# Start-up of the hybrid trunk kernel: tensor-engine warm-up matmuls, input loads moved to a second DMA queue with x in one SBUF tile, and finer splitting of the first weight pieces

A Trainium2 kernel in Tile, reviewed for correctness before it was run.

## The reference

~~~python
import math
import jax, jax.numpy as jnp
from jax import lax
import numpy as np
D_MODEL = 1024
BATCH = 1
SEQ = 256
DEPTH = 2
GRID_W = 64
NA_HEADS = 8
NA_HEAD_DIM = 64
NA_WIDTH = NA_HEADS * NA_HEAD_DIM
NA_KH = 8
NA_KW = 16
NA_QB = 16
NA_KB = NA_QB + NA_KW
NA_NCB = GRID_W // NA_QB
HY_WIDTH = D_MODEL - NA_WIDTH
D_MIX = NA_WIDTH + HY_WIDTH
SHORT_CONV = 3
FILTER_EMB = 33
FILTER_ORDER = 64
DECAY_TARGET = 1e-2
FAST_DECAY_PCT = 0.3
SLOW_DECAY_PCT = 1.5
MAX_DECAY = math.log(DECAY_TARGET) / FAST_DECAY_PCT
MIN_DECAY = math.log(DECAY_TARGET) / SLOW_DECAY_PCT
D_FF = 2816
PLE_DIM = 256
EPS = 1e-6
kernel_name = 'hybrid_na_hyena_macaron_block'
def _rms(x):
    xf = x.astype(jnp.float32)
    return (xf * lax.rsqrt(jnp.mean(xf * xf, axis=-1, keepdims=True) + EPS)).astype(x.dtype)
def rmsnorm(x, g):
    return _rms(x) * g
def swiglu(h, w_gate, w_up, w_down):
    return (jax.nn.silu(h @ w_gate) * (h @ w_up)) @ w_down
def neighbourhood_attention(q, k, v, rpb):
    B, L, H, dh = q.shape
    rows = L // GRID_W
    kh = min(NA_KH, rows)
    nk = kh * NA_KB
    r = jnp.arange(rows)
    row_start = jnp.clip(r - kh // 2, 0, rows - kh)
    key_rows = row_start[:, None] + jnp.arange(kh)[None, :]
    qcol = jnp.arange(NA_NCB)[:, None] * NA_QB + jnp.arange(NA_QB)[None, :]
    band_c0 = jnp.clip(jnp.arange(NA_NCB) * NA_QB - NA_KW // 2, 0, GRID_W - NA_KB)
    key_cols = band_c0[:, None] + jnp.arange(NA_KB)[None, :]
    key_idx = (key_rows[:, None, :, None] * GRID_W + key_cols[None, :, None, :]).reshape(rows, NA_NCB, nk)
    kg = k[:, key_idx]
    vg = v[:, key_idx]
    qb = q.reshape(B, rows, NA_NCB, NA_QB, H, dh)
    s = jnp.einsum('brjqhd,brjkhd->bhrjqk', qb, kg).astype(jnp.float32) * (dh ** -0.5)
    krow = jnp.broadcast_to(key_rows[:, :, None], (rows, kh, NA_KB)).reshape(rows, nk)
    kcol = jnp.broadcast_to(key_cols[:, None, :], (NA_NCB, kh, NA_KB)).reshape(NA_NCB, nk)
    dr = krow - r[:, None]
    dc = kcol[:, None, :] - qcol[:, :, None]
    qcs = jnp.clip(qcol - NA_KW // 2, 0, GRID_W - NA_KW)
    mask = (kcol[:, None, :] >= qcs[..., None]) & (kcol[:, None, :] < qcs[..., None] + NA_KW)
    dr_idx = (dr + NA_KH - 1)[:, None, None, :]
    dc_idx = jnp.clip(dc + NA_KW - 1, 0, 2 * NA_KW - 2)[None]
    bias = rpb[:, dr_idx, dc_idx].astype(jnp.float32)
    s = jnp.where(mask[None, None, None], s + bias[None], -jnp.inf)
    prob = jax.nn.softmax(s, axis=-1).astype(vg.dtype)
    o = jnp.einsum('bhrjqk,brjkhd->brjqhd', prob, vg)
    return o.reshape(B, L, H * dh)
def short_conv(u, w, b):
    up = jnp.pad(u, ((0, 0), (1, 1), (0, 0)))
    return up[:, :-2] * w[0] + up[:, 1:-1] * w[1] + up[:, 2:] * w[2] + b
def implicit_filter(L, w_f1, b_f1, w_f2, b_f2, w_f3, b_f3, w_f4, freq):
    bands = (FILTER_EMB - 1) // 2
    t = jnp.linspace(0.0, 1.0, L, dtype=jnp.float32)[:, None]
    w = 2.0 * math.pi * jnp.arange(L, dtype=jnp.float32)[:, None] / L
    f = jnp.linspace(1e-4, bands - 1, bands, dtype=jnp.float32)[None, :]
    z = jnp.concatenate([t, jnp.cos(f * w), -jnp.sin(f * w)], axis=-1)
    h = jnp.sin(freq * (z @ w_f1 + b_f1))
    h = jnp.sin(freq * (h @ w_f2 + b_f2))
    h = jnp.sin(freq * (h @ w_f3 + b_f3))
    h = (h @ w_f4).astype(jnp.float32)
    deltas = jnp.abs(jnp.linspace(MIN_DECAY, MAX_DECAY, HY_WIDTH, dtype=jnp.float32))
    decay = jnp.exp(-t * deltas[None, :])
    h = h.reshape(L, 2, HY_WIDTH) * decay[:, None, :]
    h_fwd, h_bwd = h[:, 0], h[:, 1]
    k = jnp.concatenate([h_fwd[:1] + h_bwd[:1], h_fwd[1:], jnp.zeros((1, HY_WIDTH), jnp.float32),
                         h_bwd[1:][::-1]], axis=0)
    return k / jnp.sum(jnp.abs(k), axis=0, keepdims=True)
def long_conv(u, k, bias):
    L = u.shape[1]
    n = 2 * L
    u_f = jnp.fft.rfft(u.astype(jnp.float32), n=n, axis=1)
    k_f = jnp.fft.rfft(k, n=n, axis=0)
    y = jnp.fft.irfft(u_f * k_f[None], n=n, axis=1)[:, :L]
    return y.astype(u.dtype) + u * bias
def setup_inputs(seed: int = 0) -> dict:
    key = jax.random.key(seed)
    ks = iter(jax.random.split(key, 40))
    def nrm(shape, scale):
        return jax.random.normal(next(ks), shape, jnp.float32) * scale
    def gain(shape):
        return 1.0 + nrm(shape, 0.02)
    D = DEPTH
    return {
        'x': nrm((BATCH, SEQ, D_MODEL), 1.0),
        'p': nrm((DEPTH, BATCH, SEQ, PLE_DIM), 1.0),
        'g_ffa': gain((D, D_MODEL)),
        'w_ffa_gate': nrm((D, D_MODEL, D_FF), D_MODEL ** -0.5),
        'w_ffa_up': nrm((D, D_MODEL, D_FF), D_MODEL ** -0.5),
        'w_ffa_down': nrm((D, D_FF, D_MODEL), D_FF ** -0.5),
        'g_mix': gain((D, D_MODEL)),
        'w_in': nrm((D, D_MODEL, 3 * NA_WIDTH + 3 * HY_WIDTH), D_MODEL ** -0.5),
        'na_rpb': nrm((D, NA_HEADS, 2 * NA_KH - 1, 2 * NA_KW - 1), 0.02),
        'w_sc': nrm((D, SHORT_CONV, 3 * HY_WIDTH), SHORT_CONV ** -0.5),
        'b_sc': nrm((D, 3 * HY_WIDTH), 0.02),
        'w_f1': nrm((D, FILTER_EMB, FILTER_ORDER), FILTER_EMB ** -0.5),
        'b_f1': nrm((D, FILTER_ORDER), 0.02),
        'w_f2': nrm((D, FILTER_ORDER, FILTER_ORDER), FILTER_ORDER ** -0.5),
        'b_f2': nrm((D, FILTER_ORDER), 0.02),
        'w_f3': nrm((D, FILTER_ORDER, FILTER_ORDER), FILTER_ORDER ** -0.5),
        'b_f3': nrm((D, FILTER_ORDER), 0.02),
        'w_f4': nrm((D, FILTER_ORDER, 2 * HY_WIDTH), FILTER_ORDER ** -0.5),
        'filt_freq': gain((D, FILTER_ORDER)),
        'hy_bias': nrm((D, HY_WIDTH), 1.0),
        'g_out': gain((D, D_MIX)),
        'w_out': nrm((D, D_MIX, D_MODEL), D_MIX ** -0.5),
        'g_ffb': gain((D, D_MODEL)),
        'w_ffb_gate': nrm((D, D_MODEL, D_FF), D_MODEL ** -0.5),
        'w_ffb_up': nrm((D, D_MODEL, D_FF), D_MODEL ** -0.5),
        'w_ffb_down': nrm((D, D_FF, D_MODEL), D_FF ** -0.5),
        'g_ple': gain((D, D_MODEL)),
        'w_ple_gate': nrm((D, D_MODEL, D_MODEL), D_MODEL ** -0.5),
        'w_ple_proj': nrm((D, PLE_DIM, D_MODEL), PLE_DIM ** -0.5),
        'g_final': gain((D_MODEL,)),
    }
def reference(x, p, g_ffa, w_ffa_gate, w_ffa_up, w_ffa_down, g_mix, w_in, na_rpb, w_sc, b_sc,
              w_f1, b_f1, w_f2, b_f2, w_f3, b_f3, w_f4, filt_freq, hy_bias, g_out, w_out,
              g_ffb, w_ffb_gate, w_ffb_up, w_ffb_down, g_ple, w_ple_gate, w_ple_proj, g_final):
    B, L, _ = x.shape
    for i in range(DEPTH):
        x = x + 0.5 * swiglu(rmsnorm(x, g_ffa[i]), w_ffa_gate[i], w_ffa_up[i], w_ffa_down[i])
        u = rmsnorm(x, g_mix[i]) @ w_in[i]
        q, k, v, hy = jnp.split(u, [NA_WIDTH, 2 * NA_WIDTH, 3 * NA_WIDTH], axis=-1)
        hs = (B, L, NA_HEADS, NA_HEAD_DIM)
        y_na = neighbourhood_attention(q.reshape(hs), k.reshape(hs), v.reshape(hs), na_rpb[i])
        hy = short_conv(hy, w_sc[i], b_sc[i])
        x0, x1, hv = jnp.split(hy, 3, axis=-1)
        filt = implicit_filter(L, w_f1[i], b_f1[i], w_f2[i], b_f2[i], w_f3[i], b_f3[i], w_f4[i], filt_freq[i])
        y_hy = x0 * long_conv(hv * x1, filt, hy_bias[i])
        y = jnp.concatenate([_rms(y_na), _rms(y_hy)], axis=-1) * g_out[i]
        x = x + y @ w_out[i]
        x = x + 0.5 * swiglu(rmsnorm(x, g_ffb[i]), w_ffb_gate[i], w_ffb_up[i], w_ffb_down[i])
        x = x + jax.nn.sigmoid(rmsnorm(x, g_ple[i]) @ w_ple_gate[i]) * (p[i] @ w_ple_proj[i])
    return rmsnorm(x, g_final)
_drawn_inputs = setup_inputs
def setup_inputs(seed=0):
    import zlib
    import numpy as np
    out = dict(_drawn_inputs(seed))
    spreads = {}
    factors = {'g_ffa': 3.857,
     'na_rpb': 5.227,
     'b_f1': 8.0,
     'b_f2': 8.0,
     'b_f3': 8.0,
     'filt_freq': 8.0,
     'g_out': 9.646,
     'g_ffb': 7.36,
     'g_ple': 64.0,
     'g_final': 8.604}
    for name, (base, spread) in spreads.items():
        noise = np.random.default_rng([zlib.crc32(name.encode()), seed]).standard_normal(out[name].shape)
        drawn = base * np.exp(spread * noise) if base else spread * noise
        out[name] = __import__('jax').numpy.asarray(drawn.astype(out[name].dtype))
    for name, factor in factors.items():
        out[name] = (out[name] * factor).astype(out[name].dtype)
    return out
~~~

## The kernel before

This version passed the check below.

Parts that the change does not touch are left out, as marked.

~~~python
import math
from contextlib import ExitStack
import numpy as np
import concourse.bass as bass
import concourse.tile as tile
from concourse import mybir
from concourse.masks import make_identity
from concourse._compat import with_exitstack
F32 = mybir.dt.float32
F32R = mybir.dt.float32r
I32 = mybir.dt.int32
AF = mybir.ActivationFunctionType
ALU = mybir.AluOpType
AX = mybir.AxisListType
P = 128
T = 256
D = 1024
DEPTH = 2
KD = D // P
DFF = 2816
NF = DFF // P
NH = 8
HY = 512
EPS = 1e-6
HALF = 8
GROUP = 24
E = mybir.EngineType
ORDERED = {E.PE,E.Activation}
TICK = 3
NEWEST = True
EV = 1
FR = 4
STAT_F = 8
STAT_M = 6
STAT_P = 2
STAT_NA = 1
STAT_HY = 4
FILTER0 = 24
PLE_EV = 1
WBUFS = 6
DEBUG = []
SPREAD_AT = 7
SPREAD_F = 10
FILTER = 10
LAG = 0
ORDER = "g0 q0 g1 s0 q1 g2 t0 s1 g3 q2 t1 p0 u0 q3 f0 s2 f1 p1 s3 t2 x0 x1 t3 i0 p2 p3 i1 i2 i3"
MIXER = [(t[0], int(t[1])) for t in ORDER.split()]
DOWN = [(c, k) for ks in (range(16), range(16, NF)) for c in range(2) for k in ks]
DOWN += [(c, k) for c in range(2, KD) for k in range(NF)]
C_FFA, C_MIX, C_OUT, C_FFB, C_PLE = 0, 8, 16, 24, 32
C_SC, C_BSC, C_HYB, C_BF, C_FREQ = 40, 76, 88, 92, 95
NCOL = 96
PIECES = 2 * NF + 2 * 11 + 12 + 4 + 4 + 1
INV2PI = float(np.float32(1.0 / (2.0 * math.pi)))
MAGIC = 12582912.0
C1 = 6.28125
C2 = float(np.float32(round((2.0 * math.pi - C1) * 2**20) / 2**20))
C3 = float(np.float32(2.0 * math.pi - C1 - C2))
PI_LO = 3.1415925
@with_exitstack
def hybrid_trunk(ctx: ExitStack, tc: tile.TileContext, w, xT, pT, rpb, small, gfin, wf, zT, dft, idft, decay, out):
    nc = tc.nc
    V, S, G, PE = nc.vector, nc.scalar, nc.gpsimd, nc.tensor
    cp = ctx.enter_context(tc.tile_pool(name="const", bufs=1))
    rawp = ctx.enter_context(tc.tile_pool(name="raw", bufs=3))
    whp = ctx.enter_context(tc.tile_pool(name="wh", bufs=WBUFS))
    wlp = ctx.enter_context(tc.tile_pool(name="wl", bufs=WBUFS))
    k2 = ctx.enter_context(tc.tile_pool(name="k2", bufs=38))
    k1 = ctx.enter_context(tc.tile_pool(name="k1", bufs=15))
    sp = ctx.enter_context(tc.tile_pool(name="small", bufs=8))
    bp = ctx.enter_context(tc.tile_pool(name="bias", bufs=4))
    psp = ctx.enter_context(tc.tile_pool(name="ps", bufs=8, space=bass.MemoryType.PSUM))
# ... lines 73 to 78 left out
    def bank():
        return psp.tile([P, 512], F32, tag="ps", name=nm("ps"))
    def t2(dt=F32, s="t"):
        return k2.tile([P, 512], dt, tag="k2", name=nm(s))
    def t1(dt=F32, s="s"):
        return k1.tile([P, T], dt, tag="k1", name=nm(s))
# ... lines 85 to 92 left out
    class Fiber:
        def __init__(self, gen):
            self.gen, self.done = gen, False
        def step(self):
            if not self.done:
                try:
                    next(self.gen)
                except StopIteration:
                    self.done = True
        def finish(self):
            n = 0
            while not self.done:
                if self in Pace.live and not Pace.inside:
                    tick()
                else:
                    self.step()
                n += 1
                assert n < 1000
            if n > 1 and DEBUG: DEBUG.append((n, self.gen.__qualname__, Pace.total))
    def spawn(gen, first=False):
        fb = Fiber(gen)
        Pace.live.insert(0 if first else len(Pace.live), fb)
        return fb
    def tick():
        if not Pace.inside:
            Pace.inside = True
            for fb in list(Pace.live[::-1] if NEWEST else Pace.live):
                fb.step()
            Pace.live[:] = [fb for fb in Pace.live if not fb.done]
            Pace.inside = False
    def drain():
        while Pace.live:
            tick()
    def rest(n):
        for _ in range(n):
            yield
    def mm3(o, lh, ll, rh, rl, start, stop):
        PE.matmul(o, lh, rh, start=start, stop=False)
        PE.matmul(o, lh, rl, start=False, stop=False)
        PE.matmul(o, ll, rh, start=False, stop=stop)
        paced(o.free_size() // T if hasattr(o, "free_size") else o.shape[-1] // T)
    def paced(n=1):
        if not Pace.inside:
            Pace.total += 1
            Pace.count += n
            while Pace.count >= TICK:
                Pace.count -= TICK
                tick()
    class Wide:
        later = []
        @classmethod
        def mm(cls, b, lh, ll, r, start, stop, last):
            PE.matmul(b, lh, r, start=start, stop=False)
            cls.later.append((b[:, T:], ll, r[:, :T], stop))
            if last or len(cls.later) == GROUP:
                cls.flush()
            paced()
        @classmethod
        def flush(cls):
            for o, ll, rh, stop in cls.later:
                PE.matmul(o, ll, rh, start=False, stop=stop)
            cls.later.clear()
    def summed(dst, b):
        S.copy(dst, b[:, T:])
        yield
        yield
        V.tensor_add(dst, dst, b[:, :T])
    def split(src, h, l):
        S.copy(h, src)
        V.tensor_sub(l, src, f(h))
    sm = cp.tile([P, DEPTH * NCOL], F32, name="sm")
    x = [cp.tile([P, T], F32, name=f"x{c}") for c in range(KD)]
    def col(i, c):
        return sm[:, i * NCOL + c : i * NCOL + c + 1]
    onesf = cp.tile([P, P], F32, name="onesf")
    V.memset(onesf, 1.0)
    ones = cp.tile([P, P], F32R, name="ones")
    V.tensor_copy(ones, onesf)
    warm = sp.tile([P, 2], F32, tag="warm", name="warm")
    S.activation(warm, onesf[:, 0:2], AF.Silu)
    ident = cp.tile([P, P], F32, name="ident")
    make_identity(nc, ident)
    rb = cp.tile([P, T], F32, name="rb")
    acc = cp.tile([P, T], F32, name="acc")
    dft_h = cp.tile([P, 3, T], F32R, name="dft_h")
    dft_l = cp.tile([P, 3, T], F32R, name="dft_l")
    idft_h = cp.tile([P, 4, T], F32R, name="idft_h")
    idft_l = cp.tile([P, 4, T], F32R, name="idft_l")
    spec = [cp.tile([P, 512], F32, name=f"spec{m}") for m in range(4)]
    class Stream:
        loaded = 0
        parted = 0
        used = 0
        raws = {}
        ready = {}
    def load():
        n = Stream.loaded
        if n >= DEPTH * PIECES:
            return
        raw = rawp.tile([P, 16, P], F32, tag="raw", name=nm("raw"))
        src = w[n].rearrange("p (a b) -> p a b", b=P)
        if n == 0:
            nc.sync.dma_start(sm, small)
            for q in range(4):
                nc.sync.dma_start(raw[:, 4 * q : 4 * q + 4], src[:, 4 * q : 4 * q + 4])
                nc.sync.dma_start(x[q], xT[q])
        elif n == 1:
            for q in range(2):
                nc.sync.dma_start(x[4 + 2 * q], xT[4 + 2 * q])
                nc.sync.dma_start(raw[:, q * HALF : (q + 1) * HALF], src[:, q * HALF : (q + 1) * HALF])
                nc.sync.dma_start(x[5 + 2 * q], xT[5 + 2 * q])
        else:
            nc.sync.dma_start(raw, src)
        Stream.raws[n] = raw
        Stream.loaded += 1
    def part(steps=1):
        n = Stream.parted
        Stream.parted += 1
        while Stream.loaded < min(n // 2 + 2, DEPTH * PIECES):
            load()
        raw = Stream.raws[n // 2]
        h = whp.tile([P, HALF, P], F32R, tag="wh", name=nm("wh"))
        l = wlp.tile([P, HALF, P], F32R, tag="wl", name=nm("wl"))
        fb = Fiber(None)
        Stream.ready[n] = (h, l, fb)
        def go():
            k = HALF // steps
            for a in range(0, HALF, k):
                src = raw[:, n % 2 * HALF + a : n % 2 * HALF + a + k]
                S.copy(h[:, a : a + k], src)
                yield
                V.tensor_sub(l[:, a : a + k], src, f(h[:, a : a + k]))
            if n % 2:
                Stream.raws.pop(n // 2)
                load()
        fb.gen = go()
        return fb
    def half():
        n = Stream.used
        Stream.used += 1
        h, l, fb = Stream.ready.pop(n)
        fb.finish()
        refill(n - LAG)
        return h, l
    def refill(done):
        while Stream.parted < min(done + WBUFS, 2 * DEPTH * PIECES):
            Pace.live.insert(0, part())
    class Tiles:
        def __init__(self):
            self.at, self.cur = 0, None
        def next(self):
            if self.at % HALF == 0:
                self.cur = half()
            h, l = self.cur
            j = self.at % HALF
            self.at += 1
            return h[:, j], l[:, j]
# ... lines 250 to 262 left out
    class Squares:
        def __init__(self, ac, n, join=True):
            self.ac, self.n, self.join, self.seen, self.parts = ac, n, join, 0, []
        def add(self, src):
            self.seen += 1
            q = self.ac if self.seen == 1 else t1(s="q")
            S.activation(q, src, AF.Square)
            last = self.seen == self.n
            if self.seen > 1 and (self.join or not last):
                G.tensor_add(self.ac, self.ac, q)
            if last:
                self.parts.extend([self.ac] if self.join else [self.ac, q])
    class Norm:
        sq = None
    def new_norm(join=True):
        Norm.sq = Squares(acc, KD, join)
    def prep(i, cg, c, hl):
        g = col(i, cg + c)
# ... lines 281 to 291 left out
    def rsqrt(v, n=2):
        def tmp(dt=F32):
            return sp.tile([P, 2], dt, tag="rt", name=nm("rt"), bufs=12)[:, :n]
# ... lines 295 to 298 left out
        y = y.bitcast(F32)
        cols = [slice(tt, tt + 1) for tt in range(n)]
        for it in range(3):
            r, o = tmp(), tmp()
# ... lines 303 to 307 left out
    class Rstd:
# ... lines 309 to 311 left out
        def go(self, parts, n, behind, at):
            while not all(fb.done for fb in behind):
                yield
            yield from rest(at)
            pc = bank()
            for tt in range(2):
                for j, a in enumerate(parts):
                    PE.matmul(
                        pc[:, tt : tt + 1],
                        a[:, tt * P : (tt + 1) * P],
# ... lines 322 to 325 left out
            v = sp.tile([P, 2], F32, tag="v", name=nm("v"))
# ... lines 327 to 330 left out
            rh = sp.tile([P, 2], F32R, tag="rh", name=nm("rh"))
            rl = sp.tile([P, 2], F32, tag="rl", name=nm("rl"))
# ... lines 333 to 335 left out
            for tt in range(2):
                ts = slice(tt * P, (tt + 1) * P)
                V.tensor_scalar(dh[:, ts], ident, f(rh[:, tt : tt + 1]), None, op0=ALU.mult)
                S.activation(dl[:, ts], ident, AF.Copy, scale=rl[:, tt : tt + 1])
            yield from rest(self.spread)
            ps = bank()[:, :T]
            PE.matmul(ps, ones, dh, start=True, stop=False)
            PE.matmul(ps, ones, dl, start=False, stop=True)
            S.copy(self.dst, ps)
            self.ready = True
        def wait(self):
            while not self.ready:
# ... lines 348 to 354 left out
    def product(o, ws, xs):
        for c in range(KD):
            wh, wl = ws.next()
            xh, xl = xs[c]
            mm3(o, wh, wl, xh, xl, c == 0, c == KD - 1)
    def product2(b, ws, xs, last):
        for c in range(KD):
            wh, wl = ws.next()
            Wide.mm(b, wh, wl, xs.both(c), c == 0, c == KD - 1, last and c == KD - 1)
    def ffn(i, cg_next, i_next):
        act = []
# ... lines 366 to 392 left out
        def start(gate, up):
            hl = t2(F32R, "act")
            act.append((hl, spawn(gated(gate, up, hl))))
        heads = [bank() for _ in range(4)]
        for c in range(KD):
            for j, b in enumerate(heads):
                wh, wl = ws.next()
                Wide.mm(b, wh, wl, xs.both(c), c == 0, c == KD - 1, c % 2 and j == len(heads) - 1)
        heads = [taken(b) for b in heads]
        start(*heads[:2])
        start(*heads[2:])
        for ff in range(2, NF):
            pair = [bank(), bank()]
            for j, b in enumerate(pair):
                product2(b, ws, xs, j)
# ... lines 408 to 419 left out
        for c, k in DOWN:
            if k == 0:
                out[c] = bank()
            wh, wl = ws.next()
            hl, fb = act[k]
            fb.finish()
            Wide.mm(out[c], wh, wl, hl, k == 0, k == NF - 1, k in (15, NF - 1))
            if k == NF - 1:
                onward(i_next, cg_next, c, half_step(c, out.pop(c)))
    def stacked(src, h):
        S.copy(h, src)
        yield from rest(2)
        V.tensor_sub(h[64:], src[64:], f(h[64:]))
    def filter_steps(i):
        go = lambda: rest(FILTER)
        zr, r = t1(), t2()
        nc.sync.dma_start(zr, zT)
        nc.sync.dma_start(r[:, : 3 * P], wf[i, :, : 3 * P])
        yield from rest(FILTER0)
        h = t1(F32R)
# ... lines 440 to 443 left out
        for n in range(3):
            ps = bank()[:, :T]
            PE.matmul(ps, wh[:, n * P : (n + 1) * P], h, start=True, stop=False)
            PE.matmul(ps, wl[:, n * P : (n + 1) * P], h, start=False, stop=True)
            yield from rest(FR)
            a = t1()
# ... lines 450 to 463 left out
            if n == 0 and i == 0:
                fr = t2()
                nc.sync.dma_start(v2(fr), dft.rearrange("a p f -> p a f"))
            if n == 1 and i == 0:
                yield
# ... lines 469 to 471 left out
            if n == 1:
                w4r, dec = [], []
                for d in range(2):
                    r = t2()
                    nc.sync.dma_start(r, wf[i, :, 3 * P + 512 * d : 3 * P + 512 * (d + 1)])
                    w4r.append(r)
                    r = t2(s="dec")
                    nc.sync.dma_start(r, decay[d])
                    dec.append(r)
            yield from rest(FR + 4)
# ... lines 482 to 489 left out
        for tt in range(2):
            for d in range(2):
                ps = bank()
                PE.matmul(ps, h[:, tt * P : (tt + 1) * P], w4[d][0], start=True, stop=False)
                PE.matmul(ps, h[:, tt * P : (tt + 1) * P], w4[d][1], start=False, stop=True)
                yield from rest(FR)
                q = t2()
# ... lines 497 to 501 left out
        parts = []
        total = bank()
        for tt in range(2):
            o, b = halves[2 * tt : 2 * tt + 2]
# ... lines 506 to 523 left out
            yield from rest(FR + 2)
            PE.matmul(total, ones, mh, start=tt == 0, stop=False)
            PE.matmul(total, ones, ml, start=False, stop=tt == 1)
        rn = t2()
        yield
        V.reciprocal(rn, total)
        for m in range(2):
            both = []
            for tt in range(2):
                ps = bank()
                cs = slice(m * P, (m + 1) * P)
                mm3(ps, dft_h[:, tt, cs], dft_l[:, tt, cs], *parts[tt][2 * m : 2 * m + 2], True, True)
                yield from rest(FR)
                q = t2()
# ... lines 538 to 543 left out
        if i == 0:
            for m in range(2):
                r = t2()
                nc.sync.dma_start(v2(r), idft[2 * m : 2 * m + 2].rearrange("m p t -> p m t"))
                yield from rest(FR)
                split(v2(r), idft_h[:, 2 * m : 2 * m + 2], idft_l[:, 2 * m : 2 * m + 2])
    def mixer(i):
        xs = Inputs()
        ws = Tiles()
        def columns(between=None):
            b = bank()
            product(b[:, :T], ws, xs)
            if between:
# ... lines 557 to 615 left out
        class Head:
            def __init__(self, pair, par):
                self.par = par
                self.bias = bp.tile([P, 2, T], F32, tag="bias", name=nm("bias"))
# ... lines 620 to 628 left out
            def softmax(self, b):
# ... lines 630 to 633 left out
                mx = sp.tile([P, 2], F32, tag="mx", name=nm("mx"))
                V.tensor_reduce(mx, v2(s), axis=AX.X, op=ALU.max, negate=True)
                yield from rest(2)
                su = sp.tile([P, 2], F32, tag="su", name=nm("su"))
                for tt in range(2):
                    cs = slice(tt * T, (tt + 1) * T)
                    S.activation(e[:, cs], s[:, cs], AF.Exp, bias=mx[:, tt : tt + 1], accum_out=su[:, tt : tt + 1])
                yield from rest(2)
                ri = sp.tile([P, 2], F32, tag="ri", name=nm("ri"))
                V.reciprocal(ri, su)
                yield
                for tt in range(2):
                    cs = slice(tt * T, (tt + 1) * T)
                    S.activation(e[:, cs], e[:, cs], AF.Copy, scale=ri[:, tt : tt + 1])
            def turn(self):
                self.fb.finish()
                b = bank()
                for kt in range(2):
                    for tt in range(2):
                        PE.transpose(
                            b[:, kt * T + tt * P : kt * T + (tt + 1) * P],
                            self.e[:, tt * T + kt * P : tt * T + (kt + 1) * P],
                            ident,
                        )
                self.h, self.l = t2(F32R), t2(F32R)
                self.fb = spawn(self.parts(b), True)
            def parts(self, b):
                S.copy(self.h, b)
# ... lines 662 to 664 left out
        nsq, hsq = Squares(t1(s="nacc"), 4), Squares(t1(s="hacc"), 4)
        def head_norm(src, sq, ch, hl):
            g = col(i, C_OUT + ch)
            S.activation(hl[:, :T], src, AF.Copy, scale=g)
            sq.add(src)
            yield
            V.scalar_tensor_tensor(hl[:, T:], src, g, f(hl[:, :T]), op0=ALU.mult, op1=ALU.subtract)
        def attend(pair, hs):
            vfb.finish()
            ps = bank()[:, :T]
            n = 0
            for h in hs:
                h.fb.finish()
                for kt in range(2):
                    cs = slice((pair % 2) * 256 + h.par * P, (pair % 2) * 256 + (h.par + 1) * P)
                    ks = slice(kt * T, (kt + 1) * T)
                    a, b = vh[kt][pair // 2][:, cs], vl[kt][pair // 2][:, cs]
                    mm3(ps, a, b, h.h[:, ks], h.l[:, ks], n == 0, n == 3)
                    n += 1
# ... lines 684 to 726 left out
        def u_turned():
            for tt in range(2):
                b = bank()
                for c in range(4):
                    u[c][1].finish()
                    PE.transpose(b[:, c * P : (c + 1) * P], u[c][0][:, tt::2], ident)
                h, l = t2(F32R), t2(F32R)
                def go(b=b, h=h, l=l):
# ... lines 735 to 758 left out
        def forward(a):
            ps = []
            for m in (a, 2 + a):
                b = bank()
                for tt in range(2):
                    at, cs = tt * (1 + a), slice(m // 2 * P, (m // 2 + 1) * P)
                    uT[tt][2].finish()
                    mm3(b, dft_h[:, at, cs], dft_l[:, at, cs], *uT[tt][:2], tt == 0, tt == 1)
                ps.append(b)
            sfb.append(spawn(spectral(a, ps)))
        added = {}
        def project(m, parts):
            bs = [bank(), bank()]
            for q in range(2):
                h, l = half()
                for k in range(2):
                    hl, fb = parts[2 * q + k]
                    fb.finish()
                    for tt in range(2):
                        ts = slice(tt * P, (tt + 1) * P)
                        low = slice(T + tt * P, T + (tt + 1) * P)
                        mm3(bs[tt], hl[:, ts], hl[:, low], wide(h, k), wide(l, k), q == k == 0, q == k == 1)
            return bs
        def first(m, bs, st):
            yield from rest(EV)
            while st.r is None:
# ... lines 785 to 788 left out
        class Turned:
# ... lines 790 to 792 left out
            def go(self, m, bs, st, behind):
                yield from rest(EV)
                while st.r is None or not behind.done:
                    yield
                for tt in range(2):
                    t = added[m, tt]
                    V.scalar_tensor_tensor(t, bs[tt], st.r[:, tt : tt + 1], t, op0=ALU.mult, op1=ALU.add)
                yield from rest(2)
                self.banks = [bank(), bank()]
                for c in range(4):
                    for tt in range(2):
                        o = c % 2 * T + tt * P
                        t = added[m, tt][:, c * P : (c + 1) * P]
                        PE.transpose(self.banks[c // 2][:, o : o + P], t, ident)
            def add(self, c):
                while self.banks is None:
# ... lines 809 to 818 left out
        def backward(c):
            for fb in sfb:
                fb.finish()
            ps = bank()[:, :T]
            for n, m in enumerate((0, 2, 1, 3)):
                cs = slice(c * P, (c + 1) * P)
                mm3(ps, yf[m][0][:, cs], yf[m][1][:, cs], idft_h[:, m], idft_l[:, m], n == 0, n == 3)
            hl = t2(F32R, "y")
            yhy.append((hl, spawn(back(c, ps, hl))))
        vfb = spawn(values())
        qs, hs = {}, {}
        for kind, j in MIXER:
            if kind == "g":
                gated(j, columns())
            elif kind == "q":
                qs[j] = QK(columns())
            elif kind == "x":
                outer(2 * j, columns())
            elif kind == "s":
                hs[j] = scores(j, qs.pop(j))
            elif kind == "t":
                turn(hs[j])
            elif kind == "p":
                attend(j, hs.pop(j))
                if len(yna) == 4:
                    na = Rstd(None, nsq.parts, HY, [fb for _, fb in yna], STAT_NA)
            elif kind == "u":
                u_turned()
            elif kind == "f":
                forward(j)
            elif kind == "i":
                backward(j)
                if len(yhy) == 4:
                    hy = Rstd(None, hsq.parts, HY, [fb for _, fb in yhy], STAT_HY)
        behind = [spawn(first(m, project(m, yna), na)) for m in range(2)]
        new_norm()
        for m in range(2):
# ... lines 856 to 858 left out
    def ple_input(i):
        pr = t2()
        nc.sync.dma_start(v2(pr), pT[i].rearrange("(a p) t -> p a t", p=P))
        ph, pl = t2(F32R), t2(F32R)
        def go():
# ... lines 864 to 866 left out
    def ple(i, given):
# ... lines 868 to 872 left out
        pps = []
        for c in range(0, KD, 2):
            b = bank()
            for j in range(2):
                for k in range(2):
                    wh, wl = wp.next()
                    ks = slice(k * T, (k + 1) * T)
                    mm3(b[:, j * T : (j + 1) * T], wh, wl, ph[:, ks], pl[:, ks], k == 0, k == 1)
            t = t2()
# ... lines 882 to 899 left out
        new_norm()
        for c in range(KD):
            ps = bank()[:, :T]
            product(ps, ws, xs)
            onward(i + 1, C_FFA, c, update(c, ps))
    def ple_last(i, given):
# ... lines 906 to 910 left out
        for m in range(2):
            nc.sync.dma_start(gf[m], gfin[:, m * 512 : (m + 1) * 512])
        pps = {}
        for m in range(2):
            h, l = half()
            bs = [bank(), bank()]
            for k in range(2):
                for tt in range(2):
                    ts = slice(k * T + tt * P, k * T + (tt + 1) * P)
                    mm3(bs[tt], ph[:, ts], pl[:, ts], wide(h, k), wide(l, k), k == 0, k == 1)
            for tt in range(2):
# ... lines 922 to 925 left out
                pps[m, tt] = t, spawn(keep())
        for c in range(KD):
            xs.both(c)
        xt = {(m, tt): bank() for m in range(2) for tt in range(2)}
        for m, tt in xt:
            for c in range(4):
                PE.transpose(xt[m, tt][:, c * P : (c + 1) * P], x[4 * m + c][:, tt * P : (tt + 1) * P], ident)
        sums = {}
        def update(m, tt, ps, cs):
            yield from rest(PLE_EV)
            while rs.r is None:
                yield
            n = cs.stop - cs.start
            s, y, q = t2()[:, :n], t2(s="yo")[:, :n], t2()[:, :n]
            S.activation(s, ps, AF.Sigmoid, scale=rs.r[:, tt : tt + 1])
            yield
            t, fb = pps[m, tt]
            fb.finish()
            V.tensor_mul(s, s, t[:, cs])
            V.tensor_add(s, s, xt[m, tt][:, cs])
            yield
            su = sp.tile([P, 1], F32, tag="su1", name=nm("su1"), bufs=2)
            S.activation(q, s, AF.Square, accum_out=su)
            V.tensor_mul(y, s, gf[m][:, cs])
            before, ys = sums.get(tt, (EPS, []))
            v = sp.tile([P, 1], F32, tag="v1", name=nm("v1"), bufs=5)
            V.tensor_scalar(v, su, 1.0 / D, before, op0=ALU.mult, op1=ALU.add)
            sums[tt] = v, ys + [(m, cs, y)]
        def ended(tt, behind):
            for fb in behind:
                while not fb.done:
                    yield
            v, ys = sums[tt]
            r = rsqrt(v, 1)
            for j, (m, cs, y) in enumerate(ys):
                if j % 2:
                    S.activation(y, y, AF.Copy, scale=r)
                else:
                    V.tensor_scalar(y, y, r, None, op0=ALU.mult)
                at = slice(m * 512 + cs.start, m * 512 + cs.stop)
                nc.sync.dma_start(out[tt * P : (tt + 1) * P, at], y)
            yield
        whole = slice(0, 512)
        bs = [bank(), bank()]
        for q in range(4):
            h, l = half()
            for k in range(2):
                xh, xl = xs[2 * q + k]
                for tt in range(2):
                    ts = slice(tt * P, (tt + 1) * P)
                    mm3(bs[tt], xh[:, ts], xl[:, ts], wide(h, k), wide(l, k), q == k == 0, q == 3 and k == 1)
        done = {tt: [spawn(update(0, tt, bs[tt], whole))] for tt in range(2)}
        ws = []
        for tt, parts in ((0, [whole]), (1, [slice(0, 256), slice(256, 512)])):
            ts = slice(tt * P, (tt + 1) * P)
            for cs in parts:
                ps = bank()[:, cs]
                for c in range(KD):
                    if c % 2 == 0 and len(ws) == c // 2:
                        ws.append(half())
                    h, l = ws[c // 2]
                    xh, xl = xs[c]
                    mm3(ps, xh[:, ts], xl[:, ts], wide(h, c % 2)[:, cs], wide(l, c % 2)[:, cs], c == 0, c == KD - 1)
                done[tt].append(spawn(update(1, tt, ps, cs)))
            spawn(ended(tt, done[tt]))
    load()
    load()
    first = [part(2), part(2), part(), part()]
    hls = [t2(F32R, "xg") for _ in range(KD)]
    for c in range(KD):
        g = col(0, C_FFA + c)
        fb = first[c // 2]
        if c % 2 == 0 or c < 4:
            fb.step()
        S.activation(hls[c][:, :T], x[c], AF.Copy, scale=g)
        if c % 2:
            fb.finish()
        V.scalar_tensor_tensor(hls[c][:, T:], x[c], g, f(hls[c][:, :T]), op0=ALU.mult, op1=ALU.subtract)
    def squares():
        for c in range(KD):
            Norm.sq.add(x[c])
            yield
    new_norm()
    early.append(spawn(squares()))
    for _ in range(WBUFS - 4):
        Pace.live.append(part())
    scaled.extend((hl, Fiber(iter(()))) for hl in hls)
    for i in range(DEPTH):
        flt = spawn(filter_steps(i))
        ffn(i, C_MIX, i)
        flt.finish()
        mixer(i)
        given = ple_input(i)
        ffn(i, C_PLE, i)
        (ple_last if i == DEPTH - 1 else ple)(i, given)
    drain()
    assert Stream.used == 2 * DEPTH * PIECES
def _constants():
    n = 2 * T
    ang = 2.0 * np.pi * (np.outer(np.arange(T), 2 * np.arange(P) + 1) % (2 * n)) / (2 * n)
    re, im = np.cos(ang), -np.sin(ang)
    dft = np.concatenate([re, im], axis=1).reshape(P, 2, T).transpose(1, 0, 2).astype(np.float32)
    sign = 1.0 - 2.0 * (np.arange(T) % 2)
    idft = (np.stack([re.T, re.T * sign, im.T, im.T * sign]) * (2.0 / n)).astype(np.float32)
    tl = np.linspace(0.0, 1.0, T, dtype=np.float32)
    wv = (np.float32(2.0 * math.pi) * np.arange(T, dtype=np.float32) / np.float32(T)).astype(np.float32)
    fb = np.linspace(1e-4, 15.0, 16, dtype=np.float32)
    fw = (fb[None, :] * wv[:, None]).astype(np.float32)
    order = np.arange(T).reshape(P, 2).T.ravel()
    zT = np.zeros((P, T), np.float32)
    zT[:33] = zT[64:97] = np.concatenate([tl[:, None], np.cos(fw), -np.sin(fw)], axis=1)[order].T
    deltas = np.abs(np.linspace(math.log(1e-2) / 1.5, math.log(1e-2) / 0.3, HY, dtype=np.float32))
    decay = np.exp(-tl[:, None] * deltas[None, :]).astype(np.float32)[order].reshape(2, P, HY)
    return dft, idft, zT, decay
def _rpb_index():
    r, c = np.arange(T) // 64, np.arange(T) % 64
    lo = np.clip(c - 8, 0, 48)[:, None]
    ok = (c[None] >= lo) & (c[None] < lo + 16)
    at = (r[None] - r[:, None] + 7) * 31 + np.clip(c[None] - c[:, None] + 15, 0, 30)
    return np.where(ok, at, 15 * 31).reshape(2, P, T).transpose(1, 0, 2)
def _tiles(wm):
    k, m = wm.shape
    return wm.reshape(k // P, P, m // P, P).transpose(2, 0, 1, 3)
def _weights(a):
    out = np.empty((DEPTH * PIECES * 16, P, P), np.float32)
    at = 0
    def put(t):
        nonlocal at
        t = t.reshape(-1, P, P)
        out[at : at + len(t)] = t
        at += len(t)
    def swiglu(i, s):
        g, u = _tiles(a[f"w_ff{s}_gate"][i]), _tiles(a[f"w_ff{s}_up"][i])
        gu = np.stack([g, u], axis=1)
        put(gu[:2].reshape(4, KD, P, P).transpose(1, 0, 2, 3))
        put(gu[2:])
        put(_tiles(a[f"w_ff{s}_down"][i])[tuple(np.array(DOWN).T)])
    for i in range(DEPTH):
# ... lines 1064 to 1067 left out
            if kind in "gqx":
                for k in {"g": (20 + j, 16 + j), "q": (j, 4 + j), "x": (12 + 2 * j, 13 + 2 * j)}[kind]:
                    put(win[k])
        wo = _tiles(a["w_out"][i])
        for part in range(2):
            for m in range(2):
                put(wo[4 * m : 4 * m + 4, 4 * part : 4 * part + 4].transpose(1, 0, 2, 3))
        swiglu(i, "b")
        for name in ("w_ple_proj", "w_ple_gate"):
            t = _tiles(a[name][i])
            if i < DEPTH - 1:
                put(t)
            else:
                put(t[:4].transpose(1, 0, 2, 3))
                put(t[4:].transpose(1, 0, 2, 3))
    assert at == len(out)
    return np.ascontiguousarray(out.reshape(-1, 16, P, P).transpose(0, 2, 1, 3)).reshape(-1, P, 16 * P)
def _layout(a):
    small = np.zeros((P, DEPTH * NCOL), np.float32)
    def cols(v):
        return v.reshape(-1, P).T
    for i in range(DEPTH):
        b = i * NCOL
        for c, name in ((C_FFA, "g_ffa"), (C_MIX, "g_mix"), (C_OUT, "g_out"), (C_FFB, "g_ffb"), (C_PLE, "g_ple")):
            small[:, b + c : b + c + 8] = cols(a[name][i])
        for j in range(3):
            small[:, b + C_SC + 12 * j : b + C_SC + 12 * (j + 1)] = cols(a["w_sc"][i, j])
        small[:, b + C_BSC : b + C_BSC + 12] = cols(a["b_sc"][i])
        small[:, b + C_HYB : b + C_HYB + 4] = cols(a["hy_bias"][i])
        for j, name in enumerate(("b_f1", "b_f2", "b_f3", "filt_freq")):
            small[:64, b + C_BF + j] = small[64:, b + C_BF + j] = a[name][i]
    wf = np.zeros((DEPTH, P, 3 * P + 2 * HY), np.float32)
    for i in range(DEPTH):
        for j, name in enumerate(("w_f1", "w_f2", "w_f3")):
            v = a[name][i]
            for r in (0, 64):
                for c in (j * P, j * P + 64):
                    wf[i, r : r + len(v), c : c + 64] = v
        wf[i, :64, 3 * P :] = wf[i, 64:, 3 * P :] = a["w_f4"][i]
    padded = np.full((DEPTH, NH, 15 * 31 + 1), -1e30, np.float32)
    padded[:, :, :-1] = a["na_rpb"].reshape(DEPTH, NH, 15 * 31)
    rpb = padded[:, :, _rpb_index()]
    dft, idft, zT, decay = _constants()
    return {
        "w": _weights(a),
        "xT": a["x"][0].T.reshape(KD, P, T),
        "pT": a["p"][:, 0].transpose(0, 2, 1),
        "rpb": rpb,
        "small": small,
        "gfin": np.broadcast_to(a["g_final"], (P, D)),
        "wf": wf,
        "zT": zT,
        "dft": dft,
        "idft": idft,
        "decay": decay,
    }
def kernel(**inputs):
    import concourse.bacc as bacc
    from concourse.bass_utils import run_bass_kernel_spmd
    arrays = {k: np.ascontiguousarray(v) for k, v in _layout({k: np.asarray(v) for k, v in inputs.items()}).items()}
    nc = bacc.Bacc("TRN2", target_bir_lowering=False, num_devices=1)
    args = [
        nc.dram_tensor(f"in_{k}", list(v.shape), mybir.dt.from_np(v.dtype), kind="ExternalInput").ap()
        for k, v in arrays.items()
    ]
    args.append(nc.dram_tensor("out", [T, D], F32, kind="ExternalOutput").ap())
    with tile.TileContext(nc) as tc:
        hybrid_trunk(tc, *args)
    r = run_bass_kernel_spmd(nc, [{f"in_{k}": v for k, v in arrays.items()}], core_ids=[0])
    return np.ascontiguousarray(r.results[0]["out"]).reshape(1, T, D)
~~~

## The change

The change shortens the start of the kernel. While the first loads are in flight, eleven dummy matmuls on the constant `ones` keep the tensor engine busy, so that its clock is already raised when real work arrives. The residual `x` becomes one `[P, KD * T]` tile, loaded in four pieces from the scalar queue together with `sm`, so at the start the sync queue carries only weights. The first two weight pieces arrive in quarters, and all four opening halves are split into high and low parts in two steps, so the first products can start sooner.

~~~diff
--- before.py
+++ after.py
@@ -23,8 +23,9 @@
 HY = 512
 EPS = 1e-6
 HALF = 8
 GROUP = 24
+WARM = 11
 E = mybir.EngineType
 ORDERED = {E.PE,E.Activation}
 TICK = 3
 NEWEST = True
@@ -160,15 +161,23 @@
     def split(src, h, l):
         S.copy(h, src)
         V.tensor_sub(l, src, f(h))
     sm = cp.tile([P, DEPTH * NCOL], F32, name="sm")
-    x = [cp.tile([P, T], F32, name=f"x{c}") for c in range(KD)]
+    xs_all = cp.tile([P, KD * T], F32, name="x")
+    x = [xs_all[:, c * T : (c + 1) * T] for c in range(KD)]
     def col(i, c):
         return sm[:, i * NCOL + c : i * NCOL + c + 1]
     onesf = cp.tile([P, P], F32, name="onesf")
     V.memset(onesf, 1.0)
     ones = cp.tile([P, P], F32R, name="ones")
     V.tensor_copy(ones, onesf)
+    idle = bank()
+    for _ in range(WARM):
+        PE.matmul(idle, ones, ones.unsqueeze(1).to_broadcast([P, 4, P]), start=True, stop=True)
+    nc.scalar.dma_start(sm, small)
+    for q in range(4):
+        cs = slice(2 * q * T, 2 * (q + 1) * T)
+        nc.scalar.dma_start(xs_all[:, cs], xT[:, cs])
     warm = sp.tile([P, 2], F32, tag="warm", name="warm")
     S.activation(warm, onesf[:, 0:2], AF.Silu)
     ident = cp.tile([P, P], F32, name="ident")
     make_identity(nc, ident)
@@ -190,18 +199,11 @@
         if n >= DEPTH * PIECES:
             return
         raw = rawp.tile([P, 16, P], F32, tag="raw", name=nm("raw"))
         src = w[n].rearrange("p (a b) -> p a b", b=P)
-        if n == 0:
-            nc.sync.dma_start(sm, small)
+        if n < 2:
             for q in range(4):
                 nc.sync.dma_start(raw[:, 4 * q : 4 * q + 4], src[:, 4 * q : 4 * q + 4])
-                nc.sync.dma_start(x[q], xT[q])
-        elif n == 1:
-            for q in range(2):
-                nc.sync.dma_start(x[4 + 2 * q], xT[4 + 2 * q])
-                nc.sync.dma_start(raw[:, q * HALF : (q + 1) * HALF], src[:, q * HALF : (q + 1) * HALF])
-                nc.sync.dma_start(x[5 + 2 * q], xT[5 + 2 * q])
         else:
             nc.sync.dma_start(raw, src)
         Stream.raws[n] = raw
         Stream.loaded += 1
@@ -989,15 +991,14 @@
                 done[tt].append(spawn(update(1, tt, ps, cs)))
             spawn(ended(tt, done[tt]))
     load()
     load()
-    first = [part(2), part(2), part(), part()]
+    first = [part(2) for _ in range(4)]
     hls = [t2(F32R, "xg") for _ in range(KD)]
     for c in range(KD):
         g = col(0, C_FFA + c)
         fb = first[c // 2]
-        if c % 2 == 0 or c < 4:
-            fb.step()
+        fb.step()
         S.activation(hls[c][:, :T], x[c], AF.Copy, scale=g)
         if c % 2:
             fb.finish()
         V.scalar_tensor_tensor(hls[c][:, T:], x[c], g, f(hls[c][:, :T]), op0=ALU.mult, op1=ALU.subtract)
@@ -1109,9 +1110,9 @@
     rpb = padded[:, :, _rpb_index()]
     dft, idft, zT, decay = _constants()
     return {
         "w": _weights(a),
-        "xT": a["x"][0].T.reshape(KD, P, T),
+        "xT": a["x"][0].T.reshape(KD, P, T).transpose(1, 0, 2).reshape(P, KD * T),
         "pT": a["p"][:, 0].transpose(0, 2, 1),
         "rpb": rpb,
         "small": small,
         "gfin": np.broadcast_to(a["g_final"], (P, D)),
~~~

## The check

The check is the build for the chip, then a run in the instruction-level simulator with its race detector on. The run must end, and the outputs must be finite and agree with the reference within bounds. The ways it can end:

A. it passes
B. a data race: two accesses to the same memory (SBUF, PSUM or DRAM) that nothing orders, a PSUM bank conflict among them
C. a semaphore race: a wait that different increments can meet, or an increment or clear that is not ordered with a wait and can change what the wait sees
D. deadlock or hang: instructions wait on each other for ever, whether the build finds the cycle, the simulator stops, or the run times out
E. NaN or inf turns up in an output or on the way
F. wrong values: finite, but they differ from the reference by more than the check allows
G. a read of memory that was never written or still holds another tile's data, or an access out of bounds
H. the build refuses the kernel: no space, an operand or instruction that the hardware rules do not allow, or a check of the builder such as low-precision accumulation
I. the chip stops the program with an error

## The review, before the run

**Warm-up matmuls.** `PE.matmul(idle, ones, ones.unsqueeze(1).to_broadcast([P, 4, P]), start=True, stop=True)` reads `ones`, which `V.tensor_copy(ones, onesf)` writes just before. That is an ordinary tracked read after write.
- The moving operand has 4 × 128 = 512 elements per partition, with step 0 on the middle dimension. The output is `[P, 512]` F32, which is exactly one 2 KiB bank. `Wide.mm` already issues a 512-wide F32R moving operand.
- The operand ranks differ: the output is 2-D and the moving operand 3-D. Element counts agree, but no line shown earlier pairs such shapes or calls `unsqueeze` on a tile. This is the place that deserves the least trust, and a fault here would be a build refusal.
- All eleven writes come from one engine in order. The Trainium skill's page "TensorE: Matmul & The Clock Gate" says matmuls start and end in program order, so rewriting one bank needs no further ordering.
- The values are 128.0, finite and never read.

**PSUM slots.** `idle` takes one of the eight `ps` slots and has no accessor after the eleventh matmul, so its slot is released long before eight other banks are live. The next owner is also first written by the tensor engine or waits on that release. Later groups open with `start=True`, so no `has_written` bit left by `idle` reaches a result.

**x layout.** The host builds `a["x"][0].T.reshape(KD, P, T).transpose(1, 0, 2).reshape(P, KD * T)`. Element (p, c·256 + t) is therefore x[t, c·128 + p].
- The kernel slices `xs_all[:, c * T : (c + 1) * T]`, which is the same mapping.
- The four loads cover columns 0–511, 512–1023, 1024–1535 and 1536–2047, so all eight chunks are written exactly once.
- Space is unchanged: 8 × 1 KiB before, 8 KiB now.
- Users slice further, as in `x[4 * m + c][:, tt * P : (tt + 1) * P]`, and this works on a view.
- Sharing one tile can at worst add dependencies in program order, which cannot form a cycle by themselves.

**sm and the queues.** `sm` is written once, by `nc.scalar.dma_start(sm, small)`, and `load()` no longer writes it. The first read, `col(0, C_FFA + c)`, comes later in the code and waits on that DMA.
- The Activation stream is among the `ORDERED` engines, and its five DMAs precede every activation. None of them needs a reused buffer, so they cannot wait on later Activation work.
- Issuing from two queues is sound because consumers wait on DMA completion, not on queue order; Tile generates those waits.

**Weight loads.** For `n < 2`, four DMAs cover `raw[:, 0:16]` in steps of four. Raw slots number three. The load of piece 3 still happens after the last reader of piece 0 has been emitted, in the `go()` of half 1.

**Fibers.** With `part(2)`, `k` is 4. For even c the step emits the first copy. For odd c the step emits the first subtraction and the second copy, and `fb.finish()` emits the second subtraction. Every half is thus complete after its odd c, halves 2 and 3 included. `load()` still runs at the end of halves 1 and 3. `Stream.ready` and `Stream.used` count as before, and `wh`/`wl` still hold 4 + 2 = 6 halves.

**Scope.** New locals `cs`, `q` and `idle` are not taken by inner functions, which assign their own. `bank()` and `psp` exist before the new call.

**Numerics.** Splitting a half in two steps changes no arithmetic, and the products and their order are the same.

**Remaining doubt.** The left-out code that uses `ORDERED` now sees DMAs on the Activation engine, apparently for the first time. An ordering edge there follows program order and should be harmless.

Chances: A 89%, B 1%, C 1%, D 2%, E 0.5%, F 1%, G 1%, H 4%, I 0.5%.
Forecast: A

## The result

The version passed the check. It also gave the right result on a Trainium2 chip.

## Which parts matter

Each of these was run through the same check:

- the change without its part at lines 171 to 171 (from `warm = sp.tile([P, 2], F32, tag="warm", name="warm")`) of the kernel before: was refused by the build ("  line 1128, in kernel: with tile.TileContext(nc) as tc:")
- the change without its part at lines 194 to 203 (from `if n == 0:`) of the kernel before: was refused by the build ("AssertionError: in_.size() = 2048, out.size() = 32768 in_.shape = (2048,), out.shape = (128, 256) /   line 1143, in kernel: hybrid_trunk(tc, *args) /   line 1000, in hybrid_trunk: load()")

## Why

The version passed, and the Trainium2 run gave the right result. The risky places hold for the following reasons.

**`sm` and `x` change hands.** Before, `load()` wrote both. Now five transfers on the scalar queue do: `nc.scalar.dma_start(sm, small)` and four times `nc.scalar.dma_start(xs_all[:, cs], xT[:, cs])`. The slices cover columns 0–511, 512–1023, 1024–1535 and 1536–2047, so each of the 8 × 256 columns is written once. The readers, `col(0, C_FFA + c)` and `S.activation(hls[c][:, :T], x[c], ...)`, come later in the code, and the generated waits on DMA completion order them.

Without the part inserted at line 171, nothing shown loads `sm` or `x`. That variant was refused at `with tile.TileContext(nc) as tc:`. This fits tiles that are read but never loaded. The message names only the `with` line, so it does not state the reason.

**`xT` changes shape on both sides.** The host now gives `[P, KD * T]`. Without the new `load()`, the old `nc.sync.dma_start(x[q], xT[q])` takes one row of 2048 elements for a `(128, 256)` slice. The build said so: "in_.size() = 2048, out.size() = 32768". The new `load()` and the new layout therefore belong together.

The `.transpose(1, 0, 2)` before the last reshape keeps the values right: element (p, c·256 + t) is x[t, c·128 + p], as `x[c]` expects. Without it the final shape would be the same, but partition p would hold channels 8p to 8p+7. By the code this gives finite wrong values (not run).

**The warm-up bank.** `idle` is one of eight `ps` slots. All eleven writers are matmuls on one engine, nobody reads the bank, and its release depends only on them. Each writes 4 × 128 = 512 F32 columns, one full bank. The build accepted a 3-D moving operand beside a 2-D output. The groups visible above open with `start=True`, as in `c == 0` for `Wide.mm`, so the leftover 128.0 is overwritten. A group opening on that bank without a start flag could add to it (not run).

**Weight splitting.** With `part(2)`, `k` is 4. The even step emits the first copy, the odd step the first subtraction and second copy, and `fb.finish()` the rest. `finish()` runs a fiber to its end, so completeness does not depend on the number of steps. Halves 1 and 3 each call `load()` at their end. Piece 3 takes the raw slot of piece 0 only after the last reader of piece 0 is in the code. Four opening halves and two more fill `WBUFS = 6`.

**Not settled.** The removed part at line 171 holds both the warm-up matmuls and the loads, so neither was tested alone. The new stepping and the host transpose were not run separately. No timing is shown.

## On a chip

The chip run gave the right result, so the values are not left open for the run that was made. Whether eleven matmuls raise the tensor engine's clock before real work is not shown: the Trainium skill's page "TensorE: Matmul & The Clock Gate" ties this to a free-running window of about 3.4 µs, and no timing is printed above.

## The review in hindsight

The forecast of a pass was right. The deciding step was following each moved load to its new writer: "`load()` no longer writes it", the four column ranges for `x`, and the formula "Element (p, c·256 + t) is therefore x[t, c·128 + p]". Both runs with a part left out undid this hand-over and were refused: one where no shown load of `sm` and `x` remained (its message gives no reason), and one where the old loads met the new `xT`.

The place it trusted least was the 3-D broadcast moving operand against a 2-D output, with refusal as the possible outcome. The build accepted it, and the element count of 512 on both sides was the right thing to check.

The fiber trace was worked out step by step and holds, as does the placement of the load of piece 3 in the end of half 1. No real flaw stands out.

## What to carry to other kernels

When loads move to another queue or another place in the code, list every tile the old place wrote and find its new writer before the first reader; the variant without the new place was refused. When a DRAM input changes its layout, check every transfer that indexes it and recompute the address of a general element (not only element 0, which can agree by chance) on the host side and on the kernel side, since a size check catches only a wrong count. For a dummy matmul, check that its output fits one bank, that nothing reads it, and that the next group on that bank opens with a start flag.
